# A change to a kernel

A Trainium2 kernel in Tile. Each change is traced through the code before it is run; then its result is given, and at the end why.

## The inputs

From the reference program:

~~~python
D_MODEL = 1024
BATCH = 1
SEQ = 512
DEPTH = 2
HEAD_DIM = 64
CONV_CH = 256
CONV_WIDTH = 3
HGRN_HEADS = 4
HGRN_DK = 64
HGRN_DV = 64
HGRN_QK = HGRN_HEADS * HGRN_DK
HGRN_WIDTH = HGRN_HEADS * HGRN_DV
CHUNK = 64
FOX_HEADS = 8
FOX_WIDTH = FOX_HEADS * HEAD_DIM
Q_BLOCK = 128
MIX_WIDTH = CONV_CH + HGRN_WIDTH + FOX_WIDTH
MIX_IN_SIZES = (CONV_CH, CONV_CH, CONV_CH,
                HGRN_QK, HGRN_QK, HGRN_WIDTH, HGRN_WIDTH,
                FOX_WIDTH, FOX_WIDTH, FOX_WIDTH, FOX_HEADS)
MIX_IN = sum(MIX_IN_SIZES)
D_FF = 2816
EPS = 1e-6
MASK_VALUE = -1e30
kernel_name = "hybrid_parallel_conv_hgrn2_fox_macaron"
_drawn_inputs = setup_inputs
def setup_inputs(seed: int = 0) -> dict:
    key = jax.random.key(seed)
    ks = jax.random.split(key, 17)
    nrm = jax.random.normal
    f32 = jnp.float32
    return {
        "x": nrm(ks[0], (BATCH, SEQ, D_MODEL), f32),
        "ffn1_norm": 1.0 + 0.02 * nrm(ks[1], (DEPTH, D_MODEL), f32),
        "ffn1_w_in": nrm(ks[2], (DEPTH, D_MODEL, 2 * D_FF), f32) * D_MODEL ** -0.5,
        "ffn1_w_out": nrm(ks[3], (DEPTH, D_FF, D_MODEL), f32) * D_FF ** -0.5,
        "mix_norm": 1.0 + 0.02 * nrm(ks[4], (DEPTH, D_MODEL), f32),
        "w_mix_in": nrm(ks[5], (DEPTH, D_MODEL, MIX_IN), f32) * D_MODEL ** -0.5,
        "conv_w": nrm(ks[6], (DEPTH, CONV_WIDTH, CONV_CH), f32) * CONV_WIDTH ** -0.5,
        "hgrn_lb_logits": nrm(ks[7], (DEPTH, HGRN_QK), f32),
        "hgrn_out_gain": 1.0 + 0.02 * nrm(ks[8], (DEPTH, HGRN_DV), f32),
        "fox_q_gain": 1.0 + 0.02 * nrm(ks[9], (DEPTH, HEAD_DIM), f32),
        "fox_k_gain": 1.0 + 0.02 * nrm(ks[10], (DEPTH, HEAD_DIM), f32),
        "fox_f_bias": 2.0 + 0.5 * nrm(ks[11], (DEPTH, FOX_HEADS), f32),
        "w_mix_out": nrm(ks[12], (DEPTH, MIX_WIDTH, D_MODEL), f32) * MIX_WIDTH ** -0.5,
        "ffn2_norm": 1.0 + 0.02 * nrm(ks[13], (DEPTH, D_MODEL), f32),
        "ffn2_w_in": nrm(ks[14], (DEPTH, D_MODEL, 2 * D_FF), f32) * D_MODEL ** -0.5,
        "ffn2_w_out": nrm(ks[15], (DEPTH, D_FF, D_MODEL), f32) * D_FF ** -0.5,
    }
def setup_inputs(seed=0):
    import zlib
    import numpy as np
    out = dict(_drawn_inputs(seed))
    spreads = {}
    factors = {'ffn1_norm': 3.086,
     'hgrn_out_gain': 6.995,
     'fox_q_gain': 8.0,
     'fox_k_gain': 8.0,
     'ffn2_norm': 5.439}
    for name, (base, spread) in spreads.items():
        noise = np.random.default_rng([zlib.crc32(name.encode()), seed]).standard_normal(out[name].shape)
        drawn = base * np.exp(spread * noise) if base else spread * noise
        out[name] = __import__('jax').numpy.asarray(drawn.astype(out[name].dtype))
    for name, factor in factors.items():
        out[name] = (out[name] * factor).astype(out[name].dtype)
    return out
~~~

## The kernel

This version passes the check below.

~~~python
from contextlib import ExitStack
import concourse.bass as bass
import concourse.tile as tile
from concourse import mybir
from concourse._compat import with_exitstack
from concourse.masks import make_identity
F32 = mybir.dt.float32
F32R = mybir.dt.float32r
BF16 = mybir.dt.bfloat16
U8 = mybir.dt.uint8
I32 = mybir.dt.int32
AF = mybir.ActivationFunctionType
ALU = mybir.AluOpType
AX = mybir.AxisListType
LNEXP = "natural_log_exp_and_others"
SILU = "silu_and_others"
NOSYNC = mybir.DependencyInfo(mybir.DependencyClass.NoSync, mybir.DependencyReason.DATA)
BANKS = {"mm": 3, "sc": 2, "pt": 2, "po": 1}
P = 128
T = 512
D = 1024
DEPTH = 2
KD = D // P
FF = 2816
NFF = FF // P
EPS = 1e-6
CH = 64
NCH = T // CH
HD = 64
NH = 8
C_X, C_B, C_C, H_Q, H_F, H_I, H_G = (256 * i for i in range(7))
F_Q, F_K, F_V, F_F = 1792, 2304, 2816, 3328
class Trunk:
    def __init__(self, ctx, tc):
        self.tc = tc
        self.nc = tc.nc
        nc = self.nc
        self.const = ctx.enter_context(tc.tile_pool(name="const", bufs=1))
        self.res = ctx.enter_context(tc.tile_pool(name="res", bufs=1))
        self.wp = ctx.enter_context(tc.tile_pool(name="wp", bufs=1))
        self.ps = ctx.enter_context(
            tc.tile_pool(name="ps", bufs=1, space=bass.MemoryType.PSUM)
        )
        self.ident = self.const.tile([P, P], F32, tag="ident", name="ident")
        make_identity(nc, self.ident)
        self.ones_mean = self.const.tile([P, P], F32, tag="ones_mean", name="ones_mean")
        nc.vector.memset(self.ones_mean, 1.0 / D)
        self.epsc = self.const.tile([P, 1], F32, tag="epsc", name="epsc")
        nc.vector.memset(self.epsc, EPS)
        self.xT = self.res.tile([P, KD, T], F32, tag="xT", name="xT")
        self.xh = [
            self.res.tile([P, T], F32R, tag=f"xh{k}", name=f"xh{k}") for k in range(KD)
        ]
        self.xl = [
            self.res.tile([P, T], F32R, tag=f"xl{k}", name=f"xl{k}") for k in range(KD)
        ]
        self.uid = 0
        self.ntog = 0
        self.tab, self.tab_users = None, []
        self.build_consts()
    def build_consts(self):
        nc = self.nc
        c = self.const
        self.ones_r = c.tile([1, P], F32, tag="ones_r", name="ones_r")
        nc.vector.memset(self.ones_r, 1.0)
        self.ones_blk = c.tile([P, P], F32, tag="ones_blk", name="ones_blk")
        nc.vector.memset(self.ones_blk, 0.0)
        for h in range(2):
            nc.vector.memset(self.ones_blk[64 * h : 64 * h + 64, 64 * h : 64 * h + 64], 1.0 / 64)
        self.smask = c.tile([P, T], F32, tag="smask", name="smask")
        nc.vector.memset(self.smask, 1.0)
        nc.vector.memset(self.smask.rearrange("p (c t) -> p c t", t=CH)[:, :, 0:1], 0.0)
        self.identb = c.tile([P, P], BF16, tag="identb", name="identb")
        nc.vector.tensor_copy(self.identb, self.ident)
        self.utri = c.tile([P, T], F32R, tag="utri", name="utri")
        self.maskb = c.tile([P, P], BF16, tag="maskb", name="maskb")
        self.lmask = c.tile([P, 6, P], U8, tag="lmask", name="lmask")
        with self.tc.tile_pool(name="ctmp", bufs=1) as tp:
            ft = tp.tile([P, P], I32, tag="ft", name="ft")
            pt = tp.tile([P, P], I32, tag="pt", name="pt")
            nc.gpsimd.iota(ft, pattern=[[1, P]], base=0, channel_multiplier=0)
            nc.gpsimd.iota(pt, pattern=[[0, P]], base=0, channel_multiplier=1)
            ftf = tp.tile([P, P], F32, tag="ftf", name="ftf")
            ptf = tp.tile([P, P], F32, tag="ptf", name="ptf")
            nc.vector.tensor_copy(ftf, ft)
            nc.vector.tensor_copy(ptf, pt)
            x = tp.tile([P, P], I32, tag="x", name="x")
            nc.vector.tensor_tensor(x, ft, pt, op=ALU.bitwise_xor)
            xf = tp.tile([P, P], F32, tag="xf", name="xf")
            nc.vector.tensor_copy(xf, x)
            later = tp.tile([P, P], F32, tag="later", name="later")
            nc.vector.tensor_tensor(later, ftf, ptf, op=ALU.is_gt)
            a = tp.tile([P, P], F32, tag="a", name="a")
            b = tp.tile([P, P], F32, tag="b", name="b")
            for l in range(1, 7):
                nc.vector.tensor_scalar(a, xf, scalar1=float(2 ** (l - 1)), scalar2=None, op0=ALU.is_ge)
                nc.vector.tensor_scalar(b, xf, scalar1=float(2**l), scalar2=None, op0=ALU.is_lt)
                nc.vector.tensor_mul(a, a, b)
                nc.vector.tensor_mul(self.lmask[:, l - 1, :], a, later)
            nc.vector.tensor_scalar(self.maskb, later, scalar1=-1e30, scalar2=None, op0=ALU.mult)
            nc.vector.tensor_tensor(self.utri[:, :P], ftf, ptf, op=ALU.is_ge)
            of = tp.tile([P, T - P], F32, tag="of", name="of")
            nc.vector.memset(of, 1.0)
            nc.vector.tensor_copy(self.utri[:, P:], of)
    def n(self, s):
        self.uid += 1
        return f"{s}_{self.uid}"
    def bank(self, tag):
        return self.ps.tile([P, T], F32, tag=tag, name=self.n(tag), bufs=BANKS[tag])
    def next4(self):
        self.ntog += 1
        return [self.bank(t) for t in (("mm", "mm", "mm", "po"), ("sc", "sc", "pt", "pt"))[self.ntog % 2]]
    def table(self, name):
        p = self.nc.scalar.preload_act_table_set(name)
        for user in self.tab_users:
            self.tc.add_manual_dep(p.ins, user, NOSYNC, reason="table order")
        self.tab_users = []
        self.tab = p.ins.name
    def act(self, out, in_, func, **kw):
        i = self.nc.scalar.activation(out, in_, func, **kw)
        if self.tab is not None:
            self.tc.add_manual_dep(i.ins, self.tab, NOSYNC, reason="table order")
        self.tab_users.append(i.ins.name)
    def granule(self, parts, kk):
        nc = self.nc
        st = self.wp.tile([P, 2, 520], F32, tag="st", name=self.n("st"), bufs=3)
        c = 0
        for ap in parts:
            w = ap.shape[1]
            nc.sync.dma_start(
                st[:, :kk, c : c + w], ap.rearrange("(k p) c -> p k c", p=P)
            )
            c += w
        res = []
        with self.tc.high_priority():
            step = kk if c * kk <= 528 else 1
            for j in range(0, kk, step):
                hi = self.wp.tile([P, 528], F32R, tag="hi", name=self.n("hi"), bufs=4)
                lo = self.wp.tile([P, 528], F32R, tag="lo", name=self.n("lo"), bufs=4)
                h3, l3 = (
                    a[:, : step * c].rearrange("p (k c) -> p k c", k=step) for a in (hi, lo)
                )
                nc.scalar.copy(h3, st[:, j : j + step, :c])
                nc.vector.tensor_sub(l3, st[:, j : j + step, :c], h3)
                res += [(h3[:, i, :], l3[:, i, :]) for i in range(step)]
        return res
    def mm3(self, acc, ah, al, bh, bl, first, last):
        nc = self.nc
        nc.tensor.matmul(acc, ah, bh, start=first, stop=False, skip_group_check=True)
        nc.tensor.matmul(acc, ah, bl, start=False, stop=False, skip_group_check=True)
        nc.tensor.matmul(acc, al, bh, start=False, stop=last, skip_group_check=True)
    def stream(self, jobs, parts_of, act, nk, mid=None):
        k = 0
        while k < nk:
            kk = min(2, nk - k)
            if mid is not None and k == 4:
                mid()
            rows = self.granule(parts_of(k, kk), kk)
            end = k + kk == nk
            order = (
                [(job, j) for job in jobs for j in range(kk)]
                if end
                else [(job, j) for j in range(kk) for job in jobs]
            )
            for (acc, cols, toks, *more), j in order:
                ah, al = act(k + j)
                hi, lo = rows[j]
                first, last = k + j == 0 and not more, end and j == kk - 1
                if toks is None:
                    self.mm3(acc, hi[:, cols], lo[:, cols], ah, al, first, last)
                else:
                    self.mm3(acc, ah[:, toks], al[:, toks], hi[:, cols], lo[:, cols], first, last)
            k += kk
    def xact(self, k):
        return self.xh[k], self.xl[k]
    def begin_norm(self, gain_ap):
        nc = self.nc
        self.gain = self.const.tile([P, KD], F32, tag="gain", name=self.n("gain"), bufs=2)
        nc.sync.dma_start(self.gain, gain_ap.rearrange("(k p) -> p k", p=P))
        self.sqacc = None
    def norm_part(self, j, pool):
        nc = self.nc
        xj = self.xT[:, j, :]
        nc.scalar.activation(self.xh[j], xj, AF.Copy, scale=self.gain[:, j : j + 1])
        nc.vector.scalar_tensor_tensor(
            out=self.xl[j], in0=xj, scalar=self.gain[:, j : j + 1], in1=self.xh[j],
            op0=ALU.mult, op1=ALU.subtract,
        )
        if j == 0:
            self.sqacc = self.res.tile([P, T], F32, tag="sqa", name=self.n("sqa"))
            nc.scalar.activation(self.sqacc, xj, AF.Square)
        else:
            sq = pool.tile([P, T], F32, tag="t", name=self.n("sq"), bufs=self.tb)
            nc.scalar.activation(sq, xj, AF.Square)
            nc.vector.tensor_add(self.sqacc, self.sqacc, sq)
    def rsqrt(self, out, v, r, t):
        nc = self.nc
        nc.scalar.activation(t, r, AF.Square)
        nc.vector.scalar_tensor_tensor(out=t, in0=v, scalar=EPS, in1=t, op0=ALU.add, op1=ALU.mult)
        nc.vector.tensor_scalar(t, t, scalar1=-0.5, scalar2=1.5, op0=ALU.mult, op1=ALU.add)
        nc.vector.tensor_mul(out, r, t)
    def end_norm(self, bank, pool):
        nc = self.nc
        nc.tensor.matmul(bank, self.ones_mean, self.sqacc, start=True, stop=True)
        r = pool.tile([P, T], F32, tag="t", name=self.n("nr"), bufs=self.tb)
        t = pool.tile([P, T], F32, tag="t", name=self.n("nt"), bufs=self.tb)
        self.table(LNEXP)
        self.act(r, bank, AF.Ln, bias=self.epsc)
        self.act(r, r, AF.Exp, scale=-0.5)
        self.inv = self.res.tile([P, T], F32, tag="inv", name=self.n("inv"))
        self.rsqrt(self.inv, bank, r, t)
    def ffn(self, w_in, w_out, next_gain):
        nc = self.nc
        tc = self.tc
        with tc.tile_pool(name=self.n("ffn"), bufs=1) as fp:
            self.tb = 3
            for half, (f0, nf) in enumerate(((0, 12), (12, NFF - 12))):
                gh, gl = {}, {}
                for f in range(f0, f0 + nf, 2):
                    banks = self.next4()
                    def parts(k, kk, f=f):
                        r = slice(k * P, (k + kk) * P)
                        return [
                            w_in[r, f * P : (f + 2) * P],
                            w_in[r, FF + f * P : FF + (f + 2) * P],
                        ]
                    self.stream(
                        [(bk, slice(c, c + P), None) for bk, c in zip(banks, (0, 256, 128, 384))],
                        parts, self.xact, KD,
                        (lambda: self.end_norm(self.bank("pt" if self.ntog % 2 == 0 else "mm"), fp))
                        if half == 0 and f == 0 else None,
                    )
                    if half == 0 and f == 0:
                        self.table(SILU)
                    for i in range(2):
                        pg, pu = banks[2 * i], banks[2 * i + 1]
                        gi = fp.tile([P, T], F32, tag="gi", name=self.n("gi"), bufs=2)
                        ui = fp.tile([P, T], F32, tag="ui", name=self.n("ui"), bufs=2)
                        nc.vector.tensor_mul(gi, pg, self.inv)
                        nc.vector.tensor_mul(ui, pu, self.inv)
                        self.act(gi, gi, AF.Silu)
                        nc.vector.tensor_mul(ui, gi, ui)
                        q = f + i - f0
                        gh[q] = fp.tile([P, T], F32R, tag=f"gh{q}", name=self.n("gh"))
                        gl[q] = fp.tile([P, T], F32R, tag=f"gl{q}", name=self.n("gl"))
                        nc.scalar.copy(gh[q], ui)
                        nc.vector.tensor_sub(gl[q], ui, gh[q])
                if half == 1 and next_gain is not None:
                    self.begin_norm(next_gain)
                for dg in range(2):
                    banks = self.next4()
                    def parts(k, kk, dg=dg):
                        r = slice((f0 + k) * P, (f0 + k + kk) * P)
                        return [w_out[r, dg * 512 : (dg + 1) * 512]]
                    self.stream(
                        [(bk, slice(c, c + P), None) for bk, c in zip(banks, (0, 128, 256, 384))],
                        parts, lambda k: (gh[k], gl[k]), nf,
                    )
                    for i in range(4):
                        j = dg * 4 + i
                        xj = self.xT[:, j, :]
                        nc.vector.scalar_tensor_tensor(
                            out=xj, in0=banks[i], scalar=0.5, in1=xj,
                            op0=ALU.mult, op1=ALU.add,
                        )
                        if half == 1 and next_gain is not None:
                            self.norm_part(j, fp)
    def lower_bounds(self, logits):
        nc = self.nc
        with self.tc.tile_pool(name="lbt", bufs=1) as tp:
            lg = tp.tile([P, DEPTH, 2], F32, tag="lg", name="lg")
            nc.sync.dma_start(lg, logits.rearrange("l (r p) -> p l r", p=P))
            m = tp.tile([P, 2], F32, tag="m", name="m")
            nc.vector.tensor_copy(m, lg[:, 0, :])
            for l in range(1, DEPTH):
                nc.vector.tensor_max(m, m, lg[:, l, :])
            e = tp.tile([P, DEPTH, 2], F32, tag="e", name="e")
            for l in range(DEPTH):
                nc.vector.tensor_sub(e[:, l, :], lg[:, l, :], m)
            self.act(e, e, AF.Exp)
            s = tp.tile([P, 2], F32, tag="s", name="s")
            nc.vector.tensor_copy(s, e[:, 0, :])
            for l in range(1, DEPTH):
                nc.vector.tensor_add(s, s, e[:, l, :])
            nc.vector.reciprocal(s, s)
            for l in range(DEPTH):
                nc.vector.tensor_mul(e[:, l, :], e[:, l, :], s)
            self.lb = self.const.tile([P, DEPTH, 2], F32, tag="lb", name="lb")
            self.lb1 = self.const.tile([P, DEPTH, 2], F32, tag="lb1", name="lb1")
            cum = tp.tile([P, 2], F32, tag="cum", name="cum")
            nc.vector.tensor_copy(cum, e[:, 0, :])
            for l in range(DEPTH):
                if l:
                    nc.vector.tensor_add(cum, cum, e[:, l, :])
                d = tp.tile([P, 2], F32, tag="d", name="d", bufs=2)
                nc.vector.tensor_sub(d, cum, e[:, 0, :])
                nc.vector.tensor_scalar(
                    self.lb[:, l, :], d, scalar1=0.0, scalar2=1.0, op0=ALU.max, op1=ALU.min
                )
                nc.vector.tensor_scalar(
                    self.lb1[:, l, :], self.lb[:, l, :], scalar1=-1.0, scalar2=1.0,
                    op0=ALU.mult, op1=ALU.add,
                )
    def mix(self, l, w, w_out, conv_w, out_gain, q_gain, k_gain, f_bias, next_gain):
        nc, tc = self.nc, self.tc
        FM2 = [slice(0, P), slice(P, 2 * P)]
        TOK = [slice(c, c + P) for c in (0, 128, 256, 384)]
        with tc.tile_pool(name=self.n("mix"), bufs=1) as mp:
            col = lambda name, n: mp.tile([P, n], F32, tag=name, name=self.n(name))
            pair = lambda p, tag, dt=F32: [
                p.tile([P, T], dt, tag=f"{tag}{i}", name=self.n(tag)) for i in range(2)
            ]
            self.yh = pair(mp, "cyh", F32R) + pair(mp, "hyh", F32R)
            self.yl = pair(mp, "cyl", F32R) + pair(mp, "hyl", F32R)
            og, qkg, fb, cw = col("og", 1), col("qkg", 1), col("fb", NH), col("cw", 6)
            as_col = lambda v: v.rearrange("(p o) -> p o", o=1)
            for h in range(2):
                nc.gpsimd.dma_start(og[64 * h : 64 * h + 64, :], as_col(out_gain))
            nc.gpsimd.dma_start(qkg[:64, :], as_col(q_gain))
            nc.gpsimd.dma_start(qkg[64:, :], as_col(k_gain))
            nc.vector.tensor_scalar(qkg[:64, :], qkg[:64, :], scalar1=HD**-0.5, scalar2=None, op0=ALU.mult)
            nc.gpsimd.dma_start(fb, f_bias.partition_broadcast(P))
            for i in range(3):
                nc.gpsimd.dma_start(
                    cw[:, 2 * i : 2 * i + 2], conv_w[i].rearrange("(c p) -> p c", p=P)
                )
            def cols(*spans):
                return lambda k, kk: [w[k * P : (k + kk) * P, a : a + n] for a, n in spans]
            def features(spans, banks, mid=None):
                bs = [self.bank(t) for t in banks]
                self.stream(
                    [(b, c, None) for b, c in zip(bs, FM2)], cols(*spans), self.xact, KD, mid
                )
                return bs
            def tokens(a):
                bs = [self.bank("mm") for _ in range(2)]
                jobs = []
                for i in range(4):
                    acc = bs[i // 2][:, 256 * (i % 2) : 256 * (i % 2) + 256]
                    jobs.append((acc, slice(0, 256), TOK[i]) + ((False,) if i % 2 else ()))
                self.stream(jobs, cols((a, 256)), self.xact, KD)
                return bs
            with tc.tile_pool(name=self.n("hg"), bufs=1) as hp:
                self.tb = 8
                bz = features([(H_F, 256)], ("mm", "mm"))
                bg = features([(H_G, 256)], ("mm", "po"), lambda: self.end_norm(self.bank("pt"), hp))
                inv = self.inv
                z, q, sg = pair(hp, "z"), pair(hp, "q"), pair(hp, "sg")
                for i in range(2):
                    nc.vector.tensor_mul(z[i], bz[i], inv)
                for i in range(2):
                    nc.vector.tensor_mul(sg[i], bg[i], inv)
                self.table(SILU)
                for i in range(2):
                    self.act(sg[i], sg[i], AF.Silu)
                self.table(LNEXP)
                ib = self.bank("pt")
                for i in range(4):
                    nc.tensor.matmul(
                        ib[:, i : i + 1], inv[0:1, TOK[i]], self.ones_r[0:1, 0:1],
                        start=True, stop=True,
                    )
                self.invc, self.inv2 = col("invc", 4), col("inv2", 4)
                nc.vector.tensor_copy(self.invc, ib[:, 0:4])
                nc.vector.scalar_tensor_tensor(
                    out=self.inv2, in0=self.invc, scalar=1.0 / HD, in1=self.invc,
                    op0=ALU.mult, op1=ALU.mult,
                )
                bq = features([(H_Q, 256)], ("mm", "mm"))
                for i in range(2):
                    nc.vector.tensor_mul(q[i], bq[i], inv)
                bv = [self.bank(t) for t in ("mm", "mm", "mm", "po")]
                self.stream(
                    [(bv[i][:, :264], slice(0, 264), TOK[i]) for i in range(4)],
                    cols((H_I, 256), (F_F, 8)), self.xact, KD,
                )
                v = hp.tile([P, 4, 256], F32, tag="v", name=self.n("v"))
                zf = mp.tile([P, 4, NH], F32, tag="zf", name=self.n("zf"))
                for i in range(4):
                    nc.scalar.activation(
                        v[:, i, :], bv[i][:, :256], AF.Copy, scale=self.invc[:, i : i + 1]
                    )
                    nc.vector.scalar_tensor_tensor(
                        out=zf[:, i, :], in0=bv[i][:, 256:264], scalar=self.invc[:, i : i + 1],
                        in1=fb, op0=ALU.mult, op1=ALU.add,
                    )
                run = [self.hgrn(l, pr, hp, z[pr], q[pr], v, sg[pr], og) for pr in range(2)]
                while run:
                    for g in list(run):
                        if next(g, "end") == "end":
                            run.remove(g)
                self.fox_decay(mp, zf)
                half = [self.fox_qkv(mp, hf, tokens, TOK) for hf in range(1)]
            with tc.tile_pool(name=self.n("at"), bufs=1) as ap_:
                self.tb = 3
                self.yh += pair(ap_, "fyh0", F32R) + pair(ap_, "fyh1", F32R)
                self.yl += pair(ap_, "fyl0", F32R) + pair(ap_, "fyl1", F32R)
                self.fox_attend(ap_, 0, half[0], qkg)
                half.append(self.fox_qkv(mp, 1, tokens, TOK))
                self.fox_attend(ap_, 1, half[1], qkg)
                inv2 = ap_.tile([P, T], F32, tag="t", name=self.n("iv2"), bufs=self.tb)
                nc.scalar.activation(inv2, inv, AF.Square)
                for i in range(2):
                    bx, bc = features([(C_X + i * P, P), (C_C + i * P, P)], ("mm", "mm"))
                    self.conv_in(ap_, i, bx, bc, inv2, cw)
                bb = features([(C_B, 256)], ("mm", "mm"))
                for i in range(2):
                    self.conv_out(ap_, i, bb[i])
                self.begin_norm(next_gain)
                self.ntog = 0
                for dg in range(4):
                    banks = [self.bank(t) for t in (("mm", "mm"), ("sc", "sc"), ("pt", "pt"), ("mm", "po"))[dg]]
                    self.stream(
                        [(bk, c, None) for bk, c in zip(banks, FM2)],
                        lambda k, kk, dg=dg: [
                            w_out[k * P : (k + kk) * P, dg * 256 : (dg + 1) * 256]
                        ],
                        lambda k: (self.yh[k], self.yl[k]), KD,
                    )
                    for i in range(2):
                        j = dg * 2 + i
                        nc.vector.tensor_add(self.xT[:, j, :], banks[i], self.xT[:, j, :])
                        self.norm_part(j, ap_)
    def conv_in(self, pool, i, px, pc, inv2, cw):
        nc = self.nc
        u = pool.tile([P, T], F32, tag="t", name=self.n("cu"), bufs=self.tb)
        y = pool.tile([P, T], F32, tag=f"cy{i}", name=self.n("cy"))
        nc.scalar.copy(y, px)
        nc.vector.tensor_mul(u, pc, inv2)
        nc.vector.tensor_mul(u, u, y)
        tap = lambda j: cw[:, 2 * j + i : 2 * j + i + 1]
        nc.scalar.activation(y, u, AF.Copy, scale=tap(2))
        nc.vector.scalar_tensor_tensor(
            out=y[:, 1:], in0=u[:, : T - 1], scalar=tap(1), in1=y[:, 1:], op0=ALU.mult, op1=ALU.add
        )
        nc.vector.scalar_tensor_tensor(
            out=y[:, 2:], in0=u[:, : T - 2], scalar=tap(0), in1=y[:, 2:], op0=ALU.mult, op1=ALU.add
        )
        self.cy = getattr(self, "cy", {})
        self.cy[i] = y
    def conv_out(self, pool, i, pb):
        nc = self.nc
        y = self.cy[i]
        u = pool.tile([P, T], F32, tag="t", name=self.n("cu"), bufs=self.tb)
        nc.vector.tensor_mul(u, pb, self.inv)
        nc.vector.tensor_mul(u, y, u)
        nc.scalar.copy(self.yh[i], u)
        nc.vector.tensor_sub(self.yl[i], u, self.yh[i])
    def hgrn(self, l, pr, hp, z, q, v, sg, og):
        nc = self.nc
        tmp = lambda: hp.tile([P, T], F32, tag="t", name=self.n("t"), bufs=self.tb)
        own = lambda tag, shape: hp.tile(shape, F32, tag=f"{tag}{pr}", name=self.n(tag))
        lb, lb1 = self.lb[:, l, pr : pr + 1], self.lb1[:, l, pr : pr + 1]
        h, t, n = tmp(), tmp(), tmp()
        nc.vector.tensor_scalar(h, z, scalar1=0.0, scalar2=0.5, op0=ALU.min, op1=ALU.mult)
        nc.vector.tensor_sub(t, h, z)
        self.act(h, h, AF.Exp)
        self.act(n, t, AF.Exp)
        lf, k, b = own("lf", [P, T]), own("k", [P, T]), own("b", [P, T])
        nc.vector.scalar_tensor_tensor(out=lf, in0=n, scalar=lb, in1=h, op0=ALU.mult, op1=ALU.add)
        nc.vector.tensor_add(n, n, h)
        self.act(lf, lf, AF.Ln)
        self.act(n, n, AF.Ln)
        nc.vector.tensor_sub(lf, lf, n)
        nc.vector.tensor_tensor_scan(b, self.smask, lf, 0.0, op0=ALU.mult, op1=ALU.add)
        nc.vector.tensor_sub(t, t, n)
        self.act(t, t, AF.Exp)
        nc.scalar.activation(k, t, AF.Copy, scale=lb1)
        yield
        b3 = b.rearrange("p (c t) -> p c t", t=CH)
        kd = tmp()
        nc.vector.tensor_sub(
            kd.rearrange("p (c t) -> p c t", t=CH),
            b3[:, :, CH - 1 : CH].to_broadcast([P, NCH, CH]), b3,
        )
        self.act(kd, kd, AF.Exp)
        nc.vector.tensor_mul(kd, kd, k)
        tb = self.bank("pt")
        for i in range(4):
            nc.tensor.transpose(tb[:, i * P : (i + 1) * P], kd[:, i * P : (i + 1) * P], self.ident)
        kt = tmp()
        nc.scalar.copy(kt, tb)
        dc = own("dc", [P, NCH])
        self.act(dc, b3[:, :, CH - 1], AF.Exp)
        nc.vector.memset(dc[:, 0:1], 0.0)
        qe = own("qe", [P, T])
        self.act(qe, b, AF.Exp)
        nc.vector.tensor_mul(qe, qe, q)
        yield
        U, dec, S = tmp(), tmp(), own("S", [P, HD, NCH])
        U3, dec3 = (a.rearrange("p (v c) -> p v c", c=NCH) for a in (U, dec))
        for par in range(2):
            ub = self.bank("pt")
            r = slice(CH * par, CH * par + CH)
            for hh in range(2):
                o = slice(64 * hh, 64 * hh + 64)
                for i in range(4):
                    nc.tensor.matmul(
                        ub[o, i * HD : (i + 1) * HD],
                        kt[r, i * P + 64 * hh : i * P + 64 * hh + 64],
                        v[r, i, pr * P + 64 * hh : pr * P + 64 * hh + 64], start=True, stop=True,
                    )
            nc.scalar.copy(
                U3[:, :, par::2], ub[:, :256].rearrange("p (i v) -> p v i", i=4)
            )
        nc.scalar.copy(dec3, dc.unsqueeze(1).to_broadcast([P, HD, NCH]))
        nc.vector.tensor_tensor_scan(
            S.rearrange("p v c -> p (v c)"), dec, U, 0.0, op0=ALU.mult, op1=ALU.add
        )
        yield
        A = own("A", [P, 2, 4, P])
        for lev in range(7):
            if lev == 0:
                eq, ek = q, k
            else:
                e = tmp()
                blk = lambda a: a.rearrange("p (n two w) -> p n two w", two=2, w=2 ** (lev - 1))
                if lev == 1:
                    nc.scalar.copy(blk(e)[:, :, 0, :], blk(k)[:, :, 0, :])
                    self.act(blk(e)[:, :, 1, :], blk(lf)[:, :, 1, :], AF.Exp)
                else:
                    nb, w = T >> lev, 2 ** (lev - 1)
                    b4 = b.rearrange("p (n s) -> p n s", s=2 * w)
                    nc.vector.tensor_sub(
                        e.rearrange("p (n s) -> p n s", s=2 * w), b4,
                        b4[:, :, w - 1 : w].to_broadcast([P, nb, 2 * w]),
                    )
                    self.act(blk(e)[:, :, 0, :], blk(e)[:, :, 0, :], AF.Exp, scale=-1.0)
                    self.act(blk(e)[:, :, 1, :], blk(e)[:, :, 1, :], AF.Exp)
                    nc.vector.tensor_mul(blk(e)[:, :, 0, :], blk(e)[:, :, 0, :], blk(k)[:, :, 0, :])
                nc.vector.tensor_mul(blk(e)[:, :, 1, :], blk(e)[:, :, 1, :], blk(q)[:, :, 1, :])
                eq = ek = e
            for hh in range(2):
                sb = self.bank("sc")
                r = slice(64 * hh, 64 * hh + 64)
                for i in range(4):
                    c = slice(i * P, (i + 1) * P)
                    nc.tensor.matmul(sb[:, c], ek[r, c], eq[r, c], start=True, stop=True)
                s3 = sb.rearrange("p (i t) -> p i t", i=4)
                if lev == 0:
                    nc.vector.tensor_mul(
                        A[:, hh], s3, self.ident.unsqueeze(1).to_broadcast([P, 4, P])
                    )
                else:
                    nc.vector.copy_predicated(
                        A[:, hh], self.lmask[:, lev - 1 : lev, :].to_broadcast([P, 4, P]), s3
                    )
            yield
        ob = self.bank("po")
        for i in range(4):
            for hh in range(2):
                o = slice(64 * hh, 64 * hh + 64)
                nc.tensor.matmul(
                    ob[o, i * P : (i + 1) * P],
                    v[:, i, pr * P + 64 * hh : pr * P + 64 * hh + 64],
                    A[:, hh, i, :], start=True, stop=False, skip_group_check=True,
                )
                for c in (2 * i, 2 * i + 1):
                    if c:
                        nc.tensor.matmul(
                            ob[o, c * CH : (c + 1) * CH], S[o, :, c - 1],
                            qe[o, c * CH : (c + 1) * CH],
                            start=False, stop=c % 2 == 1, skip_group_check=True,
                        )
        o, sq, r, t = tmp(), tmp(), tmp(), tmp()
        nc.scalar.activation(sq, ob, AF.Square)
        nc.scalar.copy(o, ob)
        mb = self.bank("pt")
        nc.tensor.matmul(mb, self.ones_blk, sq, start=True, stop=True)
        self.act(r, mb, AF.Ln, bias=self.epsc)
        self.act(r, r, AF.Exp, scale=-0.5)
        self.rsqrt(r, mb, r, t)
        nc.vector.tensor_mul(o, o, r)
        nc.vector.scalar_tensor_tensor(out=o, in0=o, scalar=og, in1=sg, op0=ALU.mult, op1=ALU.mult)
        nc.scalar.copy(self.yh[2 + pr], o)
        nc.vector.tensor_sub(self.yl[2 + pr], o, self.yh[2 + pr])
    def fox_decay(self, mp, zf):
        nc = self.nc
        a = mp.tile([P, 4, NH], F32, tag="fa", name=self.n("fa"))
        lf = mp.tile([P, 4, NH], F32, tag="fl", name=self.n("fl"))
        nc.vector.scalar_tensor_tensor(out=a, in0=zf, scalar=-1.0, in1=zf, op0=ALU.mult, op1=ALU.min)
        self.act(a, a, AF.Exp)
        self.act(a, a, AF.Ln, bias=1.0)
        nc.vector.scalar_tensor_tensor(out=lf, in0=zf, scalar=0.0, in1=a, op0=ALU.min, op1=ALU.subtract)
        lh = mp.tile([P, 4, NH], F32R, tag="flh", name=self.n("flh"))
        ll = mp.tile([P, 4, NH], F32R, tag="fll", name=self.n("fll"))
        nc.scalar.copy(lh, lf)
        nc.vector.tensor_sub(ll, lf, lh)
        cb = self.bank("pt")
        for j in range(4):
            for part in (lh, ll):
                nc.tensor.matmul(
                    cb[:NH, j * P :], part[:, j, :], self.utri[:, : T - j * P],
                    start=j == 0 and part is lh, stop=j == 3 and part is ll,
                )
        self.negc = mp.tile([NH, 2, T], F32R, tag="negc", name=self.n("negc"))
        nc.scalar.activation(self.negc[:, 0, :], cb[:NH, :], AF.Copy, scale=-1.0)
        nc.vector.scalar_tensor_tensor(
            out=self.negc[:, 1, :], in0=cb[:NH, :], scalar=-1.0, in1=self.negc[:, 0, :],
            op0=ALU.mult, op1=ALU.subtract,
        )
    def fox_qkv(self, mp, hf, tokens, TOK):
        nc = self.nc
        qk = mp.tile([P, 4, 4, 2, HD], F32, tag="qk", name=self.n("qk"), bufs=2)
        for w, a in enumerate((F_Q, F_K)):
            for bi, bank in enumerate(tokens(a + 256 * hf)):
                src = bank.rearrange("p (i h d) -> p i h d", i=2, h=4)
                s8 = lambda tag: mp.tile([P, 2, 4], F32, tag=tag, name=self.n(tag), bufs=2)
                out = qk[:, 2 * bi : 2 * bi + 2, :, w, :]
                m, r, t = s8("fm"), s8("fr"), s8("ft")
                nc.scalar.activation(out, src, AF.Square)
                nc.vector.reduce_sum(m, out, axis=AX.X)
                bc = lambda c: c[:, 2 * bi : 2 * bi + 2].unsqueeze(2).to_broadcast([P, 2, 4])
                nc.vector.tensor_mul(m, m, bc(self.inv2))
                self.act(r, m, AF.Ln, bias=self.epsc)
                self.act(r, r, AF.Exp, scale=-0.5)
                self.rsqrt(r, m, r, t)
                nc.vector.tensor_mul(r, r, bc(self.invc))
                nc.vector.tensor_mul(out, src, r.unsqueeze(3).to_broadcast([P, 2, 4, HD]))
        V = mp.tile([P, 4, 4, 2, HD], F32R, tag="V", name=self.n("V"), bufs=2)
        for bi, bank in enumerate(tokens(F_V + 256 * hf)):
            for i in (2 * bi, 2 * bi + 1):
                src = bank[:, 256 * (i % 2) : 256 * (i % 2) + 256].rearrange("p (h d) -> p h d", d=HD)
                sc = self.invc[:, i : i + 1]
                nc.scalar.activation(V[:, i, :, 0, :], src, AF.Copy, scale=sc)
                nc.vector.scalar_tensor_tensor(
                    out=V[:, i, :, 1, :], in0=src, scalar=sc, in1=V[:, i, :, 0, :],
                    op0=ALU.mult, op1=ALU.subtract,
                )
        return qk, V
    def fox_prep(self, pool, h, qk, g):
        nc = self.nc
        tl = lambda p, tag: pool.tile([p, T], F32R, tag=tag, name=self.n(tag), bufs=2)
        QA, QB, KA, KB = tl(P, "QA"), tl(66, "QB"), tl(P, "KA"), tl(66, "KB")
        nc.gpsimd.dma_start(KB[64:66, :], self.negc[h : h + 1, :, :])
        nc.scalar.copy(QB[64:66, :], self.smask[64:66, 1:2].to_broadcast([2, T]))
        b = self.bank("pt")
        for i in range(4):
            nc.tensor.transpose(
                b[:, i * P : (i + 1) * P], qk[:, i, h % 4].rearrange("p w d -> p (w d)"), self.ident
            )
        nc.scalar.activation(QA[:64, :], b[:64, :], AF.Copy, scale=g[:64, :])
        nc.scalar.activation(KA[64:, :], b[64:, :], AF.Copy, scale=g[64:, :])
        nc.gpsimd.dma_start(QB[:64, :], QA[:64, :])
        nc.gpsimd.dma_start(KA[:64, :], KA[64:, :])
        nc.vector.scalar_tensor_tensor(
            out=QA[64:, :], in0=b[:64, :], scalar=g[:64, :], in1=QA[:64, :],
            op0=ALU.mult, op1=ALU.subtract,
        )
        nc.vector.scalar_tensor_tensor(
            out=KB[:64, :], in0=b[64:, :], scalar=g[64:, :], in1=KA[64:, :],
            op0=ALU.mult, op1=ALU.subtract,
        )
        return QA, QB, KA, KB
    def fox_attend(self, pool, hf, qkv, g):
        nc = self.nc
        qk, V = qkv
        tl = lambda tag, n: pool.tile([P, T], F32, tag=tag, name=self.n(tag), bufs=n)
        def scores(ops, i):
            QA, QB, KA, KB = ops
            c, n = slice(i * P, (i + 1) * P), (i + 1) * P
            sb = self.bank("sc")
            nc.tensor.matmul(sb[:, :n], QA[:, c], KA[:, :n], start=True, stop=False)
            nc.tensor.matmul(sb[:, :n], QB[:, c], KB[:, :n], start=False, stop=False)
            nc.tensor.matmul(sb[:, c], self.identb, self.maskb, start=False, stop=True)
            s1 = lambda tag: pool.tile([P, 1], F32, tag=tag, name=self.n(tag), bufs=3)
            nm, rs = s1("nm"), s1("rs")
            nc.vector.tensor_reduce(nm, sb[:, :n], axis=AX.X, op=ALU.max, negate=True)
            pb = tl("P", 3)
            self.act(pb[:, :n], sb[:, :n], AF.Exp, bias=nm, accum_out=rs)
            nc.vector.reciprocal(rs, rs)
            nc.vector.tensor_scalar(pb[:, :n], pb[:, :n], scalar1=rs, scalar2=None, op0=ALU.mult)
            return pb
        heads = range(4 * hf, 4 * hf + 4)
        items = [(h, i) for h in heads for i in range(4)]
        ops = {heads[0]: self.fox_prep(pool, heads[0], qk, g)}
        pb = {items[0]: scores(ops[heads[0]], 0)}
        for n, (h, i) in enumerate(items):
            if i == 1 and h + 1 in heads:
                ops[h + 1] = self.fox_prep(pool, h + 1, qk, g)
            if n + 1 < len(items):
                h2, i2 = items[n + 1]
                pb[h2, i2] = scores(ops[h2], i2)
            if i % 2 == 0:
                PH, PL = (
                    pool.tile([P, 4, 2, P], F32R, tag=t_, name=self.n(t_), bufs=2)
                    for t_ in ("PH", "PL")
                )
            if i == 0:
                ob = self.bank("po")
            tb = self.bank("pt")
            p = pb.pop((h, i))
            for j in range(i + 1):
                nc.tensor.transpose(tb[:, j * P : (j + 1) * P], p[:, j * P : (j + 1) * P], self.ident)
            t3 = tb.rearrange("p (j t) -> p j t", j=4)[:, : i + 1, :]
            nc.scalar.copy(PH[:, : i + 1, i % 2, :], t3)
            nc.vector.tensor_sub(PL[:, : i + 1, i % 2, :], t3, PH[:, : i + 1, i % 2, :])
            if i % 2 == 0:
                continue
            t0 = (i - 1) * P
            for j in range(i + 1):
                u = 1 if j == i else 0
                for part in (PH, PL):
                    nc.tensor.matmul(
                        ob[:, t0 + u * P : t0 + 2 * P],
                        V[:, j, h % 4].rearrange("p a d -> p (a d)"),
                        part[:, j, u:, :].rearrange("p i t -> p (i t)"),
                        start=j == 0 and part is PH, stop=j == i and part is PL,
                    )
            if i < 3:
                continue
            r = slice(64 * (h % 2), 64 * (h % 2) + 64)
            if h % 2 == 0:
                fo = tl("fo", 1)
            ft = tl("t", self.tb)
            nc.scalar.copy(ft[r, :], ob[64:, :])
            nc.vector.tensor_add(fo[r, :], ob[:64, :], ft[r, :])
            if h % 2:
                kt = 4 + h // 2
                nc.scalar.copy(self.yh[kt], fo)
                nc.vector.tensor_sub(self.yl[kt], fo, self.yh[kt])
    def load_x(self, x, gain):
        nc = self.nc
        with self.tc.tile_pool(name="xin", bufs=1) as xp:
            self.tb = 2
            xs = [xp.tile([P, D], F32, tag=f"xs{i}", name=f"xs{i}") for i in range(4)]
            for i in range(4):
                (nc.sync, nc.scalar)[i % 2].dma_start(xs[i], x[0, i * P : (i + 1) * P, :])
            self.begin_norm(gain)
            for j in range(KD):
                b = self.bank("mm" if j % 2 else "sc")
                for i in range(4):
                    nc.tensor.transpose(
                        b[:, i * P : (i + 1) * P], xs[i][:, j * P : (j + 1) * P], self.ident
                    )
                nc.scalar.copy(self.xT[:, j, :], b)
                self.norm_part(j, xp)
    def store_x(self, out):
        nc = self.nc
        with self.tc.tile_pool(name="xout", bufs=1) as xp:
            for i in range(4):
                for h in range(2):
                    b = self.bank("mm")
                    for q in range(4):
                        nc.tensor.transpose(
                            b[:, q * P : (q + 1) * P],
                            self.xT[:, h * 4 + q, i * P : (i + 1) * P], self.ident,
                        )
                    o = xp.tile([P, 512], F32, tag="o", name=self.n("o"), bufs=4)
                    if h:
                        nc.vector.tensor_copy(o, b)
                    else:
                        nc.scalar.copy(o, b)
                    nc.sync.dma_start(
                        out[0, i * P : (i + 1) * P, h * 512 : (h + 1) * 512], o
                    )
@with_exitstack
def trunk_kernel(
    ctx, tc, x, ffn1_norm, ffn1_w_in, ffn1_w_out, mix_norm, w_mix_in, conv_w,
    hgrn_lb_logits, hgrn_out_gain, fox_q_gain, fox_k_gain, fox_f_bias, w_mix_out,
    ffn2_norm, ffn2_w_in, ffn2_w_out, out,
):
    k = Trunk(ctx, tc)
    k.load_x(x, ffn1_norm[0])
    k.lower_bounds(hgrn_lb_logits)
    for l in range(DEPTH):
        k.ffn(ffn1_w_in[l], ffn1_w_out[l], mix_norm[l])
        k.mix(
            l, w_mix_in[l], w_mix_out[l], conv_w[l], hgrn_out_gain[l], fox_q_gain[l],
            fox_k_gain[l], fox_f_bias[l], ffn2_norm[l],
        )
        k.ffn(ffn2_w_in[l], ffn2_w_out[l], ffn1_norm[l + 1] if l + 1 < DEPTH else None)
    k.store_x(out)
_INS = [
    "x", "ffn1_norm", "ffn1_w_in", "ffn1_w_out", "mix_norm", "w_mix_in", "conv_w",
    "hgrn_lb_logits", "hgrn_out_gain", "fox_q_gain", "fox_k_gain", "fox_f_bias",
    "w_mix_out", "ffn2_norm", "ffn2_w_in", "ffn2_w_out",
]
def kernel(**inputs):
    import numpy as np
    import concourse.bacc as bacc
    from concourse.bass_utils import run_bass_kernel_spmd
    nc = bacc.Bacc("TRN2", target_bir_lowering=False, num_devices=1)
    arrays, args = {}, []
    for name in _INS:
        a = np.ascontiguousarray(inputs[name])
        arrays[f"in_{name}_dram"] = a
        args.append(
            nc.dram_tensor(
                f"in_{name}_dram", a.shape, mybir.dt.from_np(a.dtype), kind="ExternalInput"
            ).ap()
        )
    out = nc.dram_tensor("out_0_dram", (1, T, D), F32, kind="ExternalOutput").ap()
    with tile.TileContext(nc) as tc:
        trunk_kernel(tc, *args, out)
    r = run_bass_kernel_spmd(nc, [arrays], core_ids=[0])
    return r.results[0]["out_0_dram"]
~~~

## The check

Each version is built for the chip and then run in the instruction-level simulator with its race detector on. The run must end, and the outputs must be finite and agree with the reference within bounds. A version can fail by a data race, a semaphore race, a deadlock, NaN or inf, wrong values, a read of memory that it has not written, or a refusal by the build. The simulator fills memory that was never written with NaN and refuses most reads of bytes that still belong to an earlier tile. Tile gives a tile its slot at its first write; tiles of one tag take their slots in the order in which the code first writes them, while other ready work may be reordered; a deadlock over slots is found when the kernel is built.

## Change 1, to the kernel above

~~~diff
--- before.py
+++ after.py
@@ -57,7 +57,6 @@
         self.uid = 0
         self.ntog = 0
         self.tab, self.tab_users = None, []
-        self.build_consts()
     def build_consts(self):
         nc = self.nc
         c = self.const
@@ -301,6 +300,15 @@
                     self.lb1[:, l, :], self.lb[:, l, :], scalar1=-1.0, scalar2=1.0,
                     op0=ALU.mult, op1=ALU.add,
                 )
+            one = tp.tile([P, DEPTH, 2], F32, tag="one", name="one")
+            nc.vector.tensor_scalar(
+                one, self.lb1, scalar1=0.0, scalar2=-1e30, op0=ALU.is_equal, op1=ALU.mult
+            )
+            nc.vector.tensor_scalar(
+                self.lb1, self.lb1, scalar1=2.0**-40, scalar2=None, op0=ALU.max
+            )
+            self.act(self.lb1, self.lb1, AF.Ln)
+            nc.vector.tensor_add(self.lb1, self.lb1, one)
     def mix(self, l, w, w_out, conv_w, out_gain, q_gain, k_gain, f_bias, next_gain):
         nc, tc = self.nc, self.tc
         FM2 = [slice(0, P), slice(P, 2 * P)]
@@ -464,17 +472,20 @@
         nc.vector.tensor_sub(lf, lf, n)
         nc.vector.tensor_tensor_scan(b, self.smask, lf, 0.0, op0=ALU.mult, op1=ALU.add)
         nc.vector.tensor_sub(t, t, n)
-        self.act(t, t, AF.Exp)
-        nc.scalar.activation(k, t, AF.Copy, scale=lb1)
+        self.act(k, t, AF.Exp, bias=lb1)
+        kb = own("kb", [P, T])
+        nc.vector.scalar_tensor_tensor(
+            out=kb, in0=t, scalar=lb1, in1=b, op0=ALU.add, op1=ALU.subtract
+        )
         yield
         b3 = b.rearrange("p (c t) -> p c t", t=CH)
         kd = tmp()
-        nc.vector.tensor_sub(
+        nc.vector.tensor_add(
             kd.rearrange("p (c t) -> p c t", t=CH),
-            b3[:, :, CH - 1 : CH].to_broadcast([P, NCH, CH]), b3,
+            b3[:, :, CH - 1 : CH].to_broadcast([P, NCH, CH]),
+            kb.rearrange("p (c t) -> p c t", t=CH),
         )
         self.act(kd, kd, AF.Exp)
-        nc.vector.tensor_mul(kd, kd, k)
         tb = self.bank("pt")
         for i in range(4):
             nc.tensor.transpose(tb[:, i * P : (i + 1) * P], kd[:, i * P : (i + 1) * P], self.ident)
@@ -510,40 +521,49 @@
         yield
         A = own("A", [P, 2, 4, P])
         for lev in range(7):
+            w = 2**lev // 2
+            half = lambda a, i: a.rearrange("p (n two w) -> p n two w", two=2, w=w)[:, :, i, :]
             if lev == 0:
                 eq, ek = q, k
             else:
                 e = tmp()
-                blk = lambda a: a.rearrange("p (n two w) -> p n two w", two=2, w=2 ** (lev - 1))
+                ref = b.rearrange("p (n s) -> p n s", s=2 * w)[:, :, w - 1 : w].to_broadcast(
+                    [P, T // (2 * w), w]
+                )
                 if lev == 1:
-                    nc.scalar.copy(blk(e)[:, :, 0, :], blk(k)[:, :, 0, :])
-                    self.act(blk(e)[:, :, 1, :], blk(lf)[:, :, 1, :], AF.Exp)
+                    nc.scalar.copy(half(e, 0), half(k, 0))
+                    self.act(half(e, 1), half(lf, 1), AF.Exp)
                 else:
-                    nb, w = T >> lev, 2 ** (lev - 1)
-                    b4 = b.rearrange("p (n s) -> p n s", s=2 * w)
-                    nc.vector.tensor_sub(
-                        e.rearrange("p (n s) -> p n s", s=2 * w), b4,
-                        b4[:, :, w - 1 : w].to_broadcast([P, nb, 2 * w]),
-                    )
-                    self.act(blk(e)[:, :, 0, :], blk(e)[:, :, 0, :], AF.Exp, scale=-1.0)
-                    self.act(blk(e)[:, :, 1, :], blk(e)[:, :, 1, :], AF.Exp)
-                    nc.vector.tensor_mul(blk(e)[:, :, 0, :], blk(e)[:, :, 0, :], blk(k)[:, :, 0, :])
-                nc.vector.tensor_mul(blk(e)[:, :, 1, :], blk(e)[:, :, 1, :], blk(q)[:, :, 1, :])
+                    nc.vector.tensor_add(half(e, 0), half(kb, 0), ref)
+                    nc.vector.tensor_sub(half(e, 1), half(b, 1), ref)
+                    self.act(e, e, AF.Exp)
+                nc.vector.tensor_mul(half(e, 1), half(e, 1), half(q, 1))
                 eq = ek = e
             for hh in range(2):
                 sb = self.bank("sc")
                 r = slice(64 * hh, 64 * hh + 64)
                 for i in range(4):
                     c = slice(i * P, (i + 1) * P)
-                    nc.tensor.matmul(sb[:, c], ek[r, c], eq[r, c], start=True, stop=True)
-                s3 = sb.rearrange("p (i t) -> p i t", i=4)
+                    if lev == 0:
+                        nc.tensor.matmul(sb[:, c], ek[r, c], eq[r, c], start=True, stop=True)
+                    else:
+                        nc.tensor.matmul(
+                            sb[:, i * 64 : (i + 1) * 64], ek[r, c], half(eq[r, c], 1),
+                            start=True, stop=True,
+                        )
                 if lev == 0:
                     nc.vector.tensor_mul(
-                        A[:, hh], s3, self.ident.unsqueeze(1).to_broadcast([P, 4, P])
+                        A[:, hh], sb.rearrange("p (i t) -> p i t", i=4),
+                        self.ident.unsqueeze(1).to_broadcast([P, 4, P]),
                     )
                 else:
+                    g = 64 // w
                     nc.vector.copy_predicated(
-                        A[:, hh], self.lmask[:, lev - 1 : lev, :].to_broadcast([P, 4, P]), s3
+                        half(A[:, hh].rearrange("p i t -> p (i t)"), 1).rearrange(
+                            "p (i n) w -> p i n w", i=4
+                        ),
+                        half(self.lmask[:, lev - 1, :], 1).unsqueeze(1).to_broadcast([P, 4, g, w]),
+                        sb[:, :256].rearrange("p (i n w) -> p i n w", i=4, w=w),
                     )
             yield
         ob = self.bank("po")
@@ -632,8 +652,8 @@
         nc = self.nc
         tl = lambda p, tag: pool.tile([p, T], F32R, tag=tag, name=self.n(tag), bufs=2)
         QA, QB, KA, KB = tl(P, "QA"), tl(66, "QB"), tl(P, "KA"), tl(66, "KB")
-        nc.gpsimd.dma_start(KB[64:66, :], self.negc[h : h + 1, :, :])
-        nc.scalar.copy(QB[64:66, :], self.smask[64:66, 1:2].to_broadcast([2, T]))
+        nc.sync.dma_start(KB[64:66, :].bitcast(F32), self.negc[h : h + 1, :, :].bitcast(F32))
+        nc.gpsimd.memset(QB[64:66, :], 1.0)
         b = self.bank("pt")
         for i in range(4):
             nc.tensor.transpose(
@@ -641,8 +661,8 @@
             )
         nc.scalar.activation(QA[:64, :], b[:64, :], AF.Copy, scale=g[:64, :])
         nc.scalar.activation(KA[64:, :], b[64:, :], AF.Copy, scale=g[64:, :])
-        nc.gpsimd.dma_start(QB[:64, :], QA[:64, :])
-        nc.gpsimd.dma_start(KA[:64, :], KA[64:, :])
+        nc.sync.dma_start(QB[:64, :].bitcast(F32), QA[:64, :].bitcast(F32))
+        nc.sync.dma_start(KA[:64, :].bitcast(F32), KA[64:, :].bitcast(F32))
         nc.vector.scalar_tensor_tensor(
             out=QA[64:, :], in0=b[:64, :], scalar=g[:64, :], in1=QA[:64, :],
             op0=ALU.mult, op1=ALU.subtract,
@@ -723,18 +743,24 @@
         nc = self.nc
         with self.tc.tile_pool(name="xin", bufs=1) as xp:
             self.tb = 2
-            xs = [xp.tile([P, D], F32, tag=f"xs{i}", name=f"xs{i}") for i in range(4)]
-            for i in range(4):
-                (nc.sync, nc.scalar)[i % 2].dma_start(xs[i], x[0, i * P : (i + 1) * P, :])
+            xs = []
+            for c in range(4):
+                t = xp.tile([P, 4, 256], F32, tag=f"xs{c}", name=f"xs{c}")
+                (nc.sync, nc.scalar)[c % 2].dma_start(
+                    t, x[0, :, c * 256 : (c + 1) * 256].rearrange("(i p) d -> p i d", p=P)
+                )
+                xs.append(t)
             self.begin_norm(gain)
             for j in range(KD):
-                b = self.bank("mm" if j % 2 else "sc")
+                b = self.bank(("mm", "sc", "pt")[j % 3])
                 for i in range(4):
                     nc.tensor.transpose(
-                        b[:, i * P : (i + 1) * P], xs[i][:, j * P : (j + 1) * P], self.ident
+                        b[:, i * P : (i + 1) * P],
+                        xs[j // 2][:, i, (j % 2) * P : (j % 2) * P + P], self.ident,
                     )
                 nc.scalar.copy(self.xT[:, j, :], b)
                 self.norm_part(j, xp)
+            self.build_consts()
     def store_x(self, out):
         nc = self.nc
         with self.tc.tile_pool(name="xout", bufs=1) as xp:
~~~

### Trace

1. The hunks in order.
 - `__init__` drops `self.build_consts()`; the call moves to the end of `load_x`.
 - `lower_bounds` adds tile `one` and replaces `self.lb1` by its logarithm.
 - `hgrn` stage 1: `k` comes from one Exp with `bias=lb1`, and new tiles `kb0`/`kb1` (2048 bytes each) are written. Stage 2: `kd` uses `kb` and loses its multiply by `k`.
 - Levels: `e` is built from `kb` and `b` by halves, score matmuls write 256 columns of an "sc" bank, and `copy_predicated` takes 4-D views.
 - `fox_prep`: three DMAs move from gpsimd to sync with `bitcast(F32)`, and `QB[64:66]` is written by a gpsimd memset.
 - `load_x`: x arrives in four column tiles `[P,4,256]`, the transposes cycle through mm/sc/pt.

2. Is any constant read before the moved `build_consts`? It writes `ones_r`, `ones_blk`, `smask`, `identb`, `utri`, `maskb`, `lmask`. `load_x` reads `ident`, `gain` and `xs`; `lower_bounds` reads none of the seven; `ffn` and `end_norm` read `ones_mean` and `epsc`. `ident`, `ones_mean` and `epsc` stay in `__init__`. The first reader is `self.ones_r` in `mix`. `ctmp` now opens inside `xin` and closes before it, so nesting holds; `const` gains tiles while another pool is open, just as `gain` and `lb` do. Closed.

3. `load_x` indices. Tile c holds features 256c to 256c+255, with token i*128+p at `[p,i,:]`. j=0 reads `xs[0][:, i, 0:128]`; j=3 reads `xs[1][:, i, 128:256]`, features 384 to 511; j=7 reads `xs[3][:, i, 128:256]`, features 896 to 1023. Each transpose writes 128 columns of a 512-column bank. Tags sc and pt have two slots, mm three, and each bank is drained by `nc.scalar.copy` in the same trip. Right.

4. Can the logarithm give inf or NaN? At l=0, `d` is cum minus e[0], zero, so lb=0, lb1=1, Ln gives 0 and `one` is 0. At l=1, lb is the softmax weight and lb1 its complement. Were it exactly 0, `one` is -1e30 (computed before the clamp), the clamp gives 2^-40, and the sum is finite; Exp of it plus `t` is 0. The Ln has no `self.tab` edge as tab is None, but its name enters `tab_users`, so the first preload comes after it, as for the Exp next to it. No inf arises.

5. Algebra in `hgrn`. After `tensor_sub(t, t, n)`, old k was lb1*exp(t); new k is exp(t + ln lb1). `kb` = t + ln lb1 - b = ln k - b. Then `kd` = exp(b_last + kb) = k*exp(b_last - b), as before. `t` is no longer overwritten, so the order of `k` on ScalarE and `kb` on VectorE does not matter: both only read it, after the VectorE write that Tile tracks. Is there cancellation? |b| is a sum of at most 64 log gates, and the old code subtracted the same b values; errors stay around 1e-5. Nothing to fail.

6. Level loop by hand. lev 0: w = 1//2 = 0, but `half` is only defined, never called, and `ref` is in the other branch. lev 1: w=1, `ref` is `[P,256,1]`, unused; half(e,0) and half(e,1) are both written, `[P,256,1]` each. lev 3: w=4, 64 blocks; half 0 = kb + b at position 3, i.e. ln k - (b - ref); half 1 = b - ref. b is non-increasing within a chunk, so both exponents are at most 0, apart from rounding. lev 6: w=32, block 64 equals CH, so no block crosses the reset of `smask`. `self.act(e, e, AF.Exp)` covers only bytes the two VectorE lines wrote. So `e` is whole before the matmuls.

7. Do the halved scores land right? For lev 3, `half(eq[r,c],1)` is `[64,16,4]`, 64 elements, into `sb[:, i*64:(i+1)*64]`; lhsT is `[64,128]`, output `[128,64]`. `lmask` is non-zero only where t > s and the top differing bit is lev-1, so t has that bit set and lies in a second half: dropped columns were never copied. `copy_predicated`: out splits 512/(8)=64 blocks into i=4, n=16, w=4; the mask is `[P,16,4]` broadcast to `[P,4,16,4]`; data are columns i*64+n*4+w of the 256. At lev 6 g=2, w=32: 4*2*32=256. All match, and columns 256 to 511, not written now, are not read. Each matmul has start=True; the Trainium skill's PSUM page says that clears bits, not data, over the bank, and no group accumulates here, so earlier columns survive.

8. Are the multi-dimensional operands legal? The rhs has two free dims against one in the output with equal element counts; the SBUF page gives an operand one start and step/count pairs in a 4-D layout, so this is encodable. Three free dims on VectorE also occur in `nc.vector.tensor_mul(out, src, ...)` of `fox_qkv`. Whether the builder compares shapes rather than counts for a matmul is not printed; a small doubt remains.

9. Space. const 7584, res 53248, wp 29376, mix 54272. hg: z/q/sg 12288, t 16384, v 4096, lf/k/b/qe 16384, dc 64, S 4096, A 8192, kb 4096: 65600. Sum 210080. The "at" pool, unchanged, is 67776, sum 212256, already the larger one, against about 208 KiB. The growth fits. Tag "t" keeps eight slots and the same sequence of `tmp()` calls, with no new holder beyond `t` itself until `kb`; no slot cycle forms.

10. `fox_prep` DMAs. The Trainium skill's DMA page says a float32r destination always casts, which only SWDGE may do; with both sides bitcast to F32 there is no cast, so sync is allowed. Do bits stay rounded? `negc`, `QA` and `KA` are written as F32R by ScalarE/VectorE, and a plain copy keeps the bits. Shapes are 2x512 from `[1,2,512]`, and 64x512. `QA[64:]` written by VectorE is disjoint from `QA[:64]` read by the DMA. The sync queue now mixes these with granule loads, but no granule in front waits for a later fox DMA.

11. Memset of `QB[64:66]`: value 1.0 is exact, SBUF, start partition 64, gpsimd legal for memory. Its dtype is F32R, where `utri` used an F32 tile plus copy. Could the build refuse a memset in F32R, or F32 DMA bytes read as F32R by a matmul? No printed rule says so, and the Trainium skill does not say. The 66 rows of QB and KB are all written: rows 0 to 63 and 64 to 65.

12. Weighing. Every moved constant is written before its reader, the algebra and column maps agree, and space fits. The riskiest accesses are the F32R memset with bitcast DMAs and the strided matmul rhs; equal dtypes on each DMA and 64 elements on both matmul sides close them. The residual risk is a build refusal; a pass is expected.

Verdict before the run: it passes the check (chance of passing: 77 in 100).

### Result

The version was refused by the build.

~~~text
AssertionError: memset: ap has dtype dt.float32r, which MEMSET cannot write (the compiler back end fails NEFF generation with NCC_IXCG864, an ISA check); memset a float32 bitcast of the access pattern instead, ap.bitcast(dt.float32), which fills it with the constant's float32 bits (a float32r matmul truncates the low 12 mantissa bits of whatever the tile holds)
  line 794, in trunk_kernel: k.mix(
  line 406, in mix: self.fox_attend(ap_, 0, half[0], qkg)
  line 696, in fox_attend: ops = {heads[0]: self.fox_prep(pool, heads[0], qk, g)}
  line 656, in fox_prep: nc.gpsimd.memset(QB[64:66, :], 1.0)
~~~

## Trying a fix

Step 11 raised this question and left it open. The message says that a memset was given an access pattern of dtype float32r, which MEMSET cannot write, and the frames lead to `nc.gpsimd.memset(QB[64:66, :], 1.0)` in `fox_prep`. `tl` makes `QB` an F32R tile, and change 1 put the memset in place of a ScalarE copy from `smask`. The repair has to give the memset a float32 view of the same two rows, as the message proposes. That keeps the move to gpsimd, which restoring the copy would undo. 1.0 has twelve zero low mantissa bits, so truncation leaves it exact. The other printed memsets write `ones_mean`, `epsc`, `ones_r`, `ones_blk`, `smask`, `of` and `dc`, all F32, so none of them needs the same mend.

~~~diff
--- before.py
+++ after.py
@@ -654,5 +654,5 @@
         QA, QB, KA, KB = tl(P, "QA"), tl(66, "QB"), tl(P, "KA"), tl(66, "KB")
         nc.sync.dma_start(KB[64:66, :].bitcast(F32), self.negc[h : h + 1, :, :].bitcast(F32))
-        nc.gpsimd.memset(QB[64:66, :], 1.0)
+        nc.gpsimd.memset(QB[64:66, :].bitcast(F32), 1.0)
         b = self.bank("pt")
         for i in range(4):
~~~

The memset now names a float32 operand over the same 2 by 512 elements, so the refused dtype is gone. `KB[64:66, :].bitcast(F32)` two lines above was accepted before the stop, so the view itself should be accepted. No space total or slot count changes. The remaining risk is a fault hidden behind the first: the bitcast DMAs feeding F32R matmuls, or the space and slots settled later. The traced `hgrn` level loop already passed its builder calls, so a pass is likely. Chance of passing: 88 in 100.

The patched version passed the check.

The run confirms that the float32 view of the memset cures the fault for the check; the patched version was not run on a chip. It adds no order and gives up no part of the change. No other printed memset needs mending. The forecast puts the `KB[64:66, :].bitcast(F32)` DMA "two lines above", but it is the line directly above the memset. The moved DMAs passed only together with the rest, so no run tested them alone.

## Why change 1 failed

The rule that decides the case comes from the builder's message: MEMSET needs a destination dtype that it can write, and a float32 view of the same bytes satisfies it. Before the change, `nc.scalar.copy(QB[64:66, :], self.smask[64:66, 1:2].to_broadcast([2, T]))` protected these rows, since a ScalarE copy filled them and every printed memset had an F32 destination.

On a chip. The build refuses this version, so no program exists and nothing reaches a chip.

The trace in hindsight. Step 11 went wrong. It asked "Could the build refuse a memset in F32R" and answered only "No printed rule says so", which left the question without an answer. The words "gpsimd legal for memory" covered the engine and the memory, not the dtype. Step 12 then let "equal dtypes on each DMA" help to close the risk, though a memset is not a DMA.

The printed code hinted at the rule. `build_consts` needs ones in the F32R tile `utri`, yet runs `nc.vector.memset(of, 1.0)` on an F32 tile and then `tensor_copy`. Step 11 named that detour but did not ask why it was there. In `fox_prep` the change bitcasts both sides of three DMAs and leaves the memset bare.

The counts in steps 7 and 9 hold: 64 columns per score matmul at levels 1 to 6, and 210080 and 212256 bytes against about 208 KiB. The builder doubt in step 8 is settled by the patched version, which keeps those operands and passes.

To carry over. When a change adds a memset or turns a copy into one, look up the destination tile's dtype: the build refuses MEMSET on float32r, while a float32 bitcast of the same bytes is accepted. If the passing code fills such a tile through a float32 scratch tile, find out why before trusting a direct fill.
